# A change to a kernel

A Trainium2 kernel in raw Bass. Each change is traced through the code before it is run; then its result is given, and at the end why.

## The inputs

From the reference program:

~~~python
D_MODEL = 1024
BATCH = 1
SEQ = 1024
DEPTH = 2
GRID_W = 64
CTX_LEN = 256
EPS = 1e-6
NEG_INF = -1e30
LRU_WIDTH = D_MODEL
LRU_HEADS = 16
LRU_BLOCK = LRU_WIDTH // LRU_HEADS
LRU_C = 8.0
CONV_W = 4
CONV_LEFT = 2
FNET_WIDTH = D_MODEL
FNET_GROUPS = 8
FNET_GROUP_DIM = FNET_WIDTH // FNET_GROUPS
L0_IN_WIDTH = 2 * LRU_WIDTH + 2 * FNET_WIDTH
L0_MIX_WIDTH = LRU_WIDTH + FNET_WIDTH
HEAD_DIM = 64
N_Q_HEADS = D_MODEL // HEAD_DIM
N_KV_HEADS = 4
GQA_GROUP = N_Q_HEADS // N_KV_HEADS
Q_WIDTH = N_Q_HEADS * HEAD_DIM
KV_WIDTH = N_KV_HEADS * HEAD_DIM
L1_IN_WIDTH = 2 * Q_WIDTH + 2 * KV_WIDTH
WINDOW = 128
BLOCK = 128
ROPE_BASE = 10000.0
kernel_name = "hybrid_rglru_fourier_window_gqa_ctx_prefix"
_drawn_inputs = setup_inputs
def setup_inputs(seed: int = 0) -> dict:
    key = jax.random.key(seed)
    ks = jax.random.split(key, 32)
    f32 = jnp.float32
    d = D_MODEL
    def nrm(k, shape, s):
        return jax.random.normal(k, shape, f32) * s
    a0 = jax.random.uniform(ks[13], (2, LRU_WIDTH), f32, 0.9, 0.999)
    return {
        "x": nrm(ks[0], (BATCH, SEQ, d), 1.0),
        "c": nrm(ks[1], (BATCH, d), 1.0),
        "ctx": nrm(ks[2], (BATCH, CTX_LEN, d), 1.0),
        "c_ctx": nrm(ks[3], (d,), 1.0),
        "l0_w_mod": nrm(ks[4], (d, 3 * d), 0.5 * d ** -0.5),
        "l0_b_mod": nrm(ks[5], (3 * d,), 0.01),
        "l0_g_pre": 1.0 + nrm(ks[6], (d,), 0.05),
        "l0_g_post": 1.0 + nrm(ks[7], (d,), 0.05),
        "l0_w_in": nrm(ks[8], (d, L0_IN_WIDTH), d ** -0.5),
        "l0_w_conv": nrm(ks[9], (CONV_W, LRU_WIDTH), CONV_W ** -0.5),
        "l0_b_conv": nrm(ks[10], (LRU_WIDTH,), 0.01),
        "l0_w_a": nrm(ks[11], (2, LRU_HEADS, LRU_BLOCK, LRU_BLOCK), LRU_BLOCK ** -0.5),
        "l0_b_a": nrm(ks[12], (2, LRU_WIDTH), 0.01),
        "l0_w_x": nrm(ks[14], (2, LRU_HEADS, LRU_BLOCK, LRU_BLOCK), LRU_BLOCK ** -0.5),
        "l0_b_x": nrm(ks[15], (2, LRU_WIDTH), 0.01),
        "l0_lam": jnp.log(a0) - jnp.log1p(-a0),
        "l0_w_f": nrm(ks[16], (FNET_GROUPS, FNET_GROUP_DIM, FNET_GROUP_DIM), FNET_GROUP_DIM ** -0.5),
        "l0_b_f": nrm(ks[17], (FNET_WIDTH,), 0.01),
        "l0_w_out": nrm(ks[18], (L0_MIX_WIDTH, d), L0_MIX_WIDTH ** -0.5),
        "l1_w_mod": nrm(ks[19], (d, 3 * d), 0.5 * d ** -0.5),
        "l1_b_mod": nrm(ks[20], (3 * d,), 0.01),
        "l1_g_pre": 1.0 + nrm(ks[21], (d,), 0.05),
        "l1_g_post": 1.0 + nrm(ks[22], (d,), 0.05),
        "l1_w_in": nrm(ks[23], (d, L1_IN_WIDTH), d ** -0.5),
        "l1_sink": nrm(ks[24], (N_Q_HEADS,), 1.0),
        "l1_w_out": nrm(ks[25], (Q_WIDTH, d), Q_WIDTH ** -0.5),
    }
def setup_inputs(seed=0):
    import zlib
    import numpy as np
    out = dict(_drawn_inputs(seed))
    spreads = {}
    factors = {'l0_b_mod': 4.203,
     'l0_g_pre': 3.086,
     'l0_g_post': 3.997,
     'l0_b_conv': 7.328,
     'l0_b_a': 8.0,
     'l0_b_x': 8.0,
     'l0_b_f': 8.0,
     'l1_b_mod': 3.67,
     'l1_g_pre': 2.893,
     'l1_g_post': 3.944,
     'l1_sink': 64.0}
    for name, (base, spread) in spreads.items():
        noise = np.random.default_rng([zlib.crc32(name.encode()), seed]).standard_normal(out[name].shape)
        drawn = base * np.exp(spread * noise) if base else spread * noise
        out[name] = __import__('jax').numpy.asarray(drawn.astype(out[name].dtype))
    for name, factor in factors.items():
        out[name] = (out[name] * factor).astype(out[name].dtype)
    return out
~~~

## The kernel

This version passes the check below. Parts that the changes do not touch are left out, as marked.

~~~python
import numpy as np
from contextlib import ExitStack
import concourse.bass as bass
from concourse import mybir
F32 = mybir.dt.float32
F32R = mybir.dt.float32r
ALU = mybir.AluOpType
ACT = mybir.ActivationFunctionType
AX = mybir.AxisListType
P = 128
D = 1024
KT = D // P
N_LAT, N_CTX = 1024, 256
T = N_LAT + N_CTX
TT = T // P
LT = N_LAT // P
# ... lines 17 to 34 left out
ROWS = 5 * D
C_CONV, C_BCONV, C_BA, C_BX, C_LAM, C_BF, N_COLS = 0, 4, 5, 7, 9, 11, 12
C_HALF, C_KPOS, C_KNEG, C_KNEG2, ALL_COLS = 12, 16, 18, 20, 22
def v32(ap):
    return ap.bitcast(F32)
def with_semaphores(nc, a, stages):
    used = []
    def sem(name):
        used.append(nc.alloc_semaphore(name=name))
        return used[-1]
    a["sem"] = sem
# ... lines 46 to 48 left out
def layer0(nc, a):
    ctx = ExitStack()
    with ctx:
        def sb(name, shape, dt=F32):
            return ctx.enter_context(nc.sbuf_tensor(name, shape, dt))
        sem = a["sem"]
        h_hi, h_lo = sb("h_hi", [P, KT, T], F32R), sb("h_lo", [P, KT, T], F32R)
        cols = sb("cols", [P, ALL_COLS, KT])
        silu_c = sb("silu_c", [P, KT, 2])
# ... lines 58 to 61 left out
        setup(nc, a, work, cols, silu_c, gs, wraw, w_ld)
        mixers(nc, a, h_hi, h_lo, work, cols, silu_c, gs, wraw, w_ld)
def setup(nc, a, xT, cols, silu_c, gs, wraw, w_ld):
    ctx = ExitStack()
    with ctx:
        def sb(name, shape, dt=F32):
            return ctx.enter_context(nc.sbuf_tensor(name, shape, dt))
        sem = a["sem"]
        xt = sb("xt", [P, 2, D])
        junk = sb("junk", [P, D])
        xn = sb("xn", [P, 2, D])
        stat = sb("stat", [P, 3, TT])
        ident = sb("ident0", [P, P])
        cvec = sb("cvec", [P, KT, 2])
        th_c = sb("th_c", [P, KT, 2])
        wm = sb("wm", [P, 2, 3 * D])
        rows = sb("rows", [2, ROWS])
        mod = sb("mod", [2, 3 * D])
        sp_t = sb("sp_t", [P, 6, 2 * KT])
# ... lines 81 to 84 left out
        x_ld = [sem("x_loaded0"), sem("x_loaded1")]
# ... lines 86 to 89 left out
        thc, sc_ = sem("tanh_c"), sem("silu_c_done")
        modk, mrow, mtr, gsd = sem("mod_k_done"), sem("mod_row_done"), sem("mod_transposed"), sem("gs_done")
        spre, spost = sem("exp_lam_in"), sem("exp_lam")
# ... lines 93 to 97 left out
        def _(sp):
            sp.dma_start(cvec[:], a["cvec"]).then_inc(par, 16)
            sp.dma_start(rows[:], a["rows0"]).then_inc(par, 16)
            sp.dma_start(cols[:, 0:N_COLS, :], a["cols"]).then_inc(par, 16)
            sp.dma_start(ident[:], a["ident"]).then_inc(par, 16)
            for i in range(TT):
                if i >= 2:
                    sp.wait_ge(xs, i - 1)
                sp.dma_start(xt[:, i % 2, :], x_tile(i)).then_inc(x_ld[i % 2], 16)
                if i < KT:
                    if i >= 2:
                        sp.wait_ge(modk, i - 1)
                    sp.dma_start(wm[:, i % 2, :], a["wm0"][i * P:(i + 1) * P, :]).then_inc(wm_ld[i % 2], 16)
# ... lines 111 to 117 stand in the diff
        def _(act):
            act.wait_ge(par, 64)
            nc.scalar.activation(th_c[:], cvec[:], ACT.Tanh, scale=0.5).then_inc(thc, 1)
            act.wait_ge(spre, 1)
            nc.scalar.activation(sp_t[:, 1, :], sp_t[:, 0, :], ACT.Exp).then_inc(spost, 1)
            act.wait_ge(est, 1)
            for i in range(TT):
                act.wait_ge(x_ld[i % 2], 16 * (i // 2 + 1))
                nc.scalar.activation(junk[:], xt[:, i % 2, :], ACT.Square,
# ... lines 127 to 135 left out
            for h in range(2):
                act.wait_ge(tr, 2 * (TT - 1) + h + 1)
                nc.scalar.activation(xT[:, 4 * h:4 * h + 4, (TT - 1) * P:TT * P], pt[:, h, :, :],
                                     ACT.Copy).then_inc(te, 1)
        @blk.vector
        def _(dve):
            nc.vector.memset(eps[:], EPS).then_inc(est, 1)
            dve.wait_ge(par, 64)
            n = [0]
            def step(ins):
# ... lines 146 to 177 stand in the diff
                dve.wait_ge(rs, i + 1)
                if i >= 2:
# ... lines 180 to 185 stand in the diff
                                        rows[:, c * 512:(c + 1) * 512], ALU.add).then_inc(mrow, 1)
            for c in range(4):
                bias(c)
            dve.wait_ge(mrow, 4)
            nc.vector.scalar_tensor_tensor(out=mod[:, D:2 * D], in0=mod[:, D:2 * D], scalar=1.0,
                                           in1=rows[:, 3 * D:4 * D], op0=ALU.add, op1=ALU.mult).then_inc(mrow, 1)
# ... lines 192 to 201 stand in the diff
            for i in range(TT):
                pe.wait_ge(xs, i + 1)
                for h in range(2):
                    if i >= 1:
                        pe.wait_ge(te, 2 * (i - 1) + h + 1)
# ... lines 207 to 210 left out
                if i < KT:
                    pe.wait_ge(wm_ld[i % 2], 16 * (i // 2 + 1))
                    for c in range(6):
                        last = nc.tensor.matmul(pm[:, c * 512:(c + 1) * 512], silu_c[:, i, :],
                                                wm[:, i % 2, c * 512:(c + 1) * 512], start=(i == 0), stop=(i == KT - 1))
                    last.then_inc(modk, 1)
            pe.wait_ge(te, 2 * TT)
            pe.wait_ge(mrow, 5)
            for q in range(2 * KT):
                last = nc.tensor.transpose(pt[:, 0, 0, 2 * q:2 * q + 2], mod[:, q * P:(q + 1) * P], ident[0:2, 0:2])
# ... lines 221 to 223 left out
def mixers(nc, a, h_hi, h_lo, work, cols, silu_c, gs, wraw, w_ld):
    ctx = ExitStack()
    with ctx:
        def sb(name, shape, dt=F32):
            return ctx.enter_context(nc.sbuf_tensor(name, shape, dt))
        sem = a["sem"]
# ... lines 230 to 267 left out
        iu, om, sq, bt, hd, hs = sem("iu"), sem("one_minus_a2"), sem("root"), sem("b_ready"), sem("scan_done"), sem("h_sum")
# ... lines 269 to 332 left out
        def _(act):
# ... lines 334 to 341 left out
            def gates(t, d, first):
                for x in range(2):
                    dst = (A, B)[x]
                    if x == 0:
                        if d == 1:
                            act.wait_ge(hd, 2 * t + 1)
# ... lines 348 to 359 left out
                nc.scalar.activation(E[:, 0:T], A[:], ACT.Tanh, scale=cur[:, C_KPOS + d:C_KPOS + d + 1],
                                     bias=cur[:, C_KPOS + d:C_KPOS + d + 1]).then_inc(th, 1)
                nc.scalar.activation(C[:], A[:], ACT.Exp, scale=cur[:, C_KNEG2 + d:C_KNEG2 + d + 1],
                                     bias=cur[:, C_KNEG2 + d:C_KNEG2 + d + 1]).then_inc(e2, 1)
                act.wait_ge(e2, 2 * t + d + 1)
                act.wait_ge(th, 2 * t + d + 1)
                nc.scalar.activation(A[:], A[:], ACT.Exp, scale=cur[:, C_KNEG + d:C_KNEG + d + 1],
                                     bias=cur[:, C_KNEG + d:C_KNEG + d + 1]).then_inc(ea, 1)
# ... lines 368 to 375 left out
            def body(t, first, last):
# ... lines 377 to 434 left out
                act.wait_ge(hd, 2 * t + 2)
# ... lines 436 to 453 left out
        def _(dve):
            for k in range(KT):
                dve.wait_ge(hh, 2 * k + 2)
                for w, (at, n) in enumerate([(0, N_LAT), (N_LAT, N_CTX)]):
                    nc.vector.tensor_scalar(work[:, k, at:at + n], work[:, k, at:at + n], gs[:, 1, k, w:w + 1],
                                            gs[:, 0, k, w:w + 1], ALU.mult, ALU.add).then_inc(h32, 1)
                if k % 2 == 1:
                    dve.wait_ge(h32, 2 * k + 2)
                    nc.vector.tensor_tensor(h_lo[:, k, :], work[:, k, :], v32(h_hi[:, k, :]),
                                            ALU.subtract).then_inc(hl[1], 1)
            for i, (raw, at) in enumerate(tab_pieces):
                dve.wait_ge(tab_h, i + 1)
                nc.vector.tensor_tensor(tab_lo[:, at], raw, v32(tab_hi[:, at]), ALU.subtract).then_inc(tab_l, 1)
# ... lines 467 to 469 left out
            def body(t, first, last):
                if not first:
                    dve.wait_ge(us, t)
                nc.vector.tensor_scalar(cur[:], cols[:, :, t], 1.0, None, ALU.mult).then_inc(cu_, 1)
                dve.wait_ge(tap0, t + 1)
                for k in (1, 2):
                    nc.vector.scalar_tensor_tensor(out=E[:], in0=u_raw[:, k:k + CONV_N],
                                                   scalar=cur[:, C_CONV + k:C_CONV + k + 1], in1=E[:],
                                                   op0=ALU.mult, op1=ALU.add).then_inc(taps, 1)
# ... lines 479 to 481 left out
                for at, to, n in ((0, 0, N_LAT), (CTX_AT, N_LAT, N_CTX)):
                    nc.vector.scalar_tensor_tensor(out=u[:, to:to + n], in0=u_raw[:, at + 3:at + 3 + n],
                                                   scalar=cur[:, C_CONV + 3:C_CONV + 4], in1=E[:, at:at + n],
                                                   op0=ALU.mult, op1=ALU.add).then_inc(conv, 1)
# ... lines 486 to 506 left out
                tt(q(xf, 0), q(xf, 6), q(xf, 7), ALU.add).then_inc(bf2, 1)
                tt(q(xf, 1), q(xf, 6), q(xf, 7), ALU.subtract).then_inc(bf2, 1)
                stt(out=q(xf, 2), in0=q(fT, 1), scalar=s, in1=q(fT, 4), op0=ALU.mult, op1=ALU.add).then_inc(bf2, 1)
                stt(out=q(xf, 3), in0=q(fT, 0), scalar=s, in1=q(fT, 6), op0=ALU.mult, op1=ALU.add).then_inc(bf2, 1)
                dve.wait_ge(bf2, 4 * t + 4)
                stt(out=q(xf, 6), in0=q(fT, 1), scalar=-s, in1=q(fT, 4), op0=ALU.mult, op1=ALU.add).then_inc(bf3, 1)
                stt(out=q(xf, 7), in0=q(fT, 0), scalar=s, in1=q(fT, 6), op0=ALU.mult, op1=ALU.subtract).then_inc(bf3, 1)
# ... lines 514 to 516 left out
                tt(ab_lo[:], W4[:, 0:256], v32(ab_hi[:]), ALU.subtract).then_inc(abl, 1)
                def direction(d):
                    dve.wait_ge(gr, 12 * t + 6 * d + 6)
                    stt(out=B[:], in0=B[:], scalar=1.0, in1=u[:], op0=ALU.add, op1=ALU.mult).then_inc(iu, 1)
                    dve.wait_ge(th, 2 * t + d + 1)
                    dve.wait_ge(e2, 2 * t + d + 1)
                    stt(out=C[:], in0=C[:], scalar=1.0, in1=E[:, 0:T], op0=ALU.add, op1=ALU.mult).then_inc(om, 1)
                def scan(d):
# ... lines 525 to 529 left out
                    if d == 0:
                        if not first:
                            dve.wait_ge(mrs, 16 * t)
                        nc.vector.tensor_tensor_scan(H[:, N_LAT:T], A[:, N_LAT:T], B[:, N_LAT:T], 0.0,
                                                     ALU.mult, ALU.add).then_inc(cf, 1)
                        dve.wait_ge(cf, t + 1)
                        nc.vector.tensor_tensor_scan(H[:, 0:N_LAT], A[:, 0:N_LAT], B[:, 0:N_LAT], H[:, T - 1:T],
                                                     ALU.mult, ALU.add).then_inc(hd, 1)
                    else:
                        nc.vector.tensor_tensor_scan(rev(E), rev(A), rev(B), 0.0,
                                                     ALU.mult, ALU.add).then_inc(hd, 1)
                direction(0)
                scan(0)
                for c, (at, n) in enumerate(CHUNKS):
                    dve.wait_ge(tgf, 3 * t + c + 1)
                    stt(out=sgf[:, at:at + n], in0=sgf[:, at:at + n], scalar=1.0, in1=slab[:, c, 0:n],
                        op0=ALU.add, op1=ALU.mult).then_inc(sgfd, 1)
                direction(1)
                dve.wait_ge(pqh, t + 1)
                tt(pq_lo[:], Wf[:, 0:PQ_N], v32(pq_hi[:]), ALU.subtract).then_inc(pql, 1)
                scan(1)
                for c, (at, n) in enumerate(CHUNKS):
                    dve.wait_ge(tg, 3 * t + c + 1)
                    stt(out=B[:, at:at + n], in0=B[:, at:at + n], scalar=1.0, in1=slab[:, c, 0:n],
                        op0=ALU.add, op1=ALU.mult).then_inc(sg, 1)
# ... lines 555 to 559 left out
                tt(lat[:, 0:N_R, :], cu[:, 0:N_R, :], sv[:, 0:N_R, :], ALU.subtract).then_inc(yc, 1)
                for r in range(1, RAD - N_R + 1):
                    tt(lat[:, RAD - r, ::-1], cu[:, r, :], sv[:, r, :], ALU.add).then_inc(yc, 1)
                cx = xf[:, N_LAT:T].rearrange("p (k r) -> p r k", r=2)
                tt(cx, cu[:, N_R:N_R + 2, :], sv[:, N_R:N_R + 2, :], ALU.subtract).then_inc(yd, 1)
# ... lines 565 to 574 left out
        def _(pool):
            sub = nc.gpsimd.tensor_tensor
            def split_lo(t, j):
                pool.wait_ge(wh[j % 2], 2 * t + j // 2 + 1)
                sub(w_lo[:, j % 2].rearrange("p k n -> p (k n)"), wraw[:, j % 2, :],
                    v32(w_hi[:, j % 2].rearrange("p k n -> p (k n)")), ALU.subtract).then_inc(wl[j % 2], 1)
            def body(t, first, last):
# ... lines 582 to 584 left out
                sub(gw_lo[:], gw[:], v32(gw_hi[:]), ALU.subtract).then_inc(gwl, 1)
                pool.wait_ge(uh, t + 1)
                sub(u_lo[:], u[:], v32(u_hi[:]), ALU.subtract).then_inc(ul, 1)
                split_lo(t, SLAB_G)
                pool.wait_ge(yh, t + 1)
                sub(y_lo[:], xf[:], v32(y_hi[:]), ALU.subtract).then_inc(yl, 1)
                if not last:
                    split_lo(t + 1, SLAB_U)
                pool.wait_ge(hd, 2 * t + 2)
                sub(H[:], H[:], E[:, 0:T], ALU.add).then_inc(hs, 1)
            split_lo(0, SLAB_U)
            for k in range(0, KT, 2):
                pool.wait_ge(h32, 2 * k + 2)
                sub(h_lo[:, k, :], work[:, k, :], v32(h_hi[:, k, :]), ALU.subtract).then_inc(hl[0], 1)
# ... lines 599 to 721 left out
def out_projection0(nc, a, gs1, early, h1_ld, w1_ld):
    ctx = ExitStack()
    with ctx:
        def sb(name, shape, dt=F32):
            return ctx.enter_context(nc.sbuf_tensor(name, shape, dt))
        sem = a["sem"]
        K2 = 2 * KT
        wo_hi, wo_lo = sb("wo_hi", [P, K2, D], F32R), sb("wo_lo", [P, K2, D], F32R)
        mraw = sb("mraw", [P, 2, KT, P])
        m_hi, m_lo = (sb(n, [P, 2, 2, KT, P], F32R) for n in ("m_hi", "m_lo"))
        gpb = sb("gpb", [P, 2, D])
        xt = sb("xt2", [P, 2, D])
        x1 = sb("x1_tiles", [P, 2, D])
        xn = sb("xn2", [P, D])
        hb = sb("hb", [P, 2, KT, P])
# ... lines 737 to 744 left out
        m_ld, mh, ml = [sem("m_loaded0"), sem("m_loaded1")], [sem("m_hi0"), sem("m_hi1")], [sem("m_lo0"), sem("m_lo1")]
        x_ld = [sem("x2_loaded0"), sem("x2_loaded1")]
        half = [sem("y_half0"), sem("y_half1")]
        y1, y2, y3, yn, xd = sem("y_sum"), sem("y_root"), sem("y_rstd"), sem("y_scaled"), sem("x1_ready")
        z1, z2, z3, xnd = sem("x1_sum"), sem("x1_root"), sem("x1_rstd"), sem("xn2_ready")
# ... lines 750 to 755 stand in the diff
            return x1[0:2, q, :] if q < 2 else xn[0:2, :]
        hrow = [hb[:, i].rearrange("p k n -> p (k n)") for i in range(2)]
        brow = [hrow[0][0:2], hrow[1][0:2], junk[0:2, :], xt[0:2, 0, :], xt[0:2, 1, :]]
        wr = [x1[:, 0, :], x1[:, 1, :], hrow[0], hrow[1]]
        def loops(eng, body):
            body(0, 0, True, False)
            body(1, 1, False, False)
            with eng.Fori(1, LT // 2) as j:
                body(2 * j, 0, False, False)
# ... lines 765 to 770 stand in the diff
        def _(sp):
            def at(t):
                return t * P if isinstance(t, int) else sp.snap(t * P)
            def load_mix(t, h, first):
                n = at(t)
                if not first:
                    sp.wait_ge(ml[h], t)
                sp.dma_start(mraw[:, h], a["mixT"][h * KT:(h + 1) * KT, :, bass.ds(n, P)].rearrange("k p n -> p k n"))\
                    .then_inc(m_ld[h], 16)
            def load_x(t, s, first):
                n = at(t)
                if not first:
                    sp.wait_ge(xd, t - 1)
                sp.dma_start(xt[:, s, :], a["x"][bass.ds(n, P), :]).then_inc(x_ld[s], 16)
            def store(t, s):
                n = at(t)
# ... lines 787 to 793 stand in the diff
                    wait_low(sp, wol, k - 4)
                sp.dma_start(wr[k % 4], a["w_out0"][k * P:(k + 1) * P, :]).then_inc(wr_ld[k % 4], 16)
            load_w(0)
            load_mix(0, 0, True)
            load_w(1)
# ... lines 799 to 808 left out
            for q in range(3):
                sp.dma_start(mrow(q), a["mod1"].rearrange("w a b -> w (a b)")[:, q * D:(q + 1) * D]).then_inc(par, 16)
# ... lines 811 to 813 left out
            sp.dma_start(a["gp"][1], mrow(2)).then_inc(gst, 16)
# ... lines 815 to 825 left out
            for i in range(2):
                if i == 0:
                    sp.wait_ge(hst[0], 8 * TT)
                else:
                    sp.wait_ge(hst[1], 8 * (TT - 2))
                sp.dma_start(early[:, i, :].rearrange("p (k n) -> p k n", n=P), a["hT1"][i]).then_inc(h1_ld[i], 16)
            store(TT - 1, 1)
            for s in range(2):
                sp.wait_ge(xst[s], 8 * LT)
                sp.wait_ge(hst[s], 8 * TT)
            sp.wait_ge(gst, 16)
        @blk.scalar
        def _(act):
            def split(t, s, h):
                act.wait_ge(m_ld[h], 16 * t + 16)
                if not (isinstance(t, int) and t < 2):
                    act.wait_ge(half[h], t - 1)
                nc.scalar.activation(m_hi[:, s, h], mraw[:, h], ACT.Copy).then_inc(mh[h], 1)
            def epilogue(t, s, second):
                act.wait_ge(half[1], t + 1)
                nc.scalar.activation(junk[:], Y[:, s, :], ACT.Square, accum_out=st[:, 0, s:s + 1]).then_inc(y1, 1)
# ... lines 847 to 853 stand in the diff
                                     scale=1.0 / D).then_inc(z2, 1)
            split(0, 0, 0)
            act.wait_ge(es, 1)
            for k in range(K2):
                if k == 2:
                    split(0, 0, 1)
                act.wait_ge(wr_ld[k % 4], 16 * (k // 4 + 1))
                nc.scalar.activation(wo_hi[:, k, :], wr[k % 4], ACT.Copy).then_inc(woh, 1)
            def body(t, s, first, last):
                if not last:
                    split(t + 1, 1 - s, 0)
                    split(t + 1, 1 - s, 1)
                if not first:
                    epilogue(t - 1, 1 - s, True)
            loops(act, body)
            epilogue(TT - 1, 1, True)
        @blk.vector
        def _(dve):
            nc.vector.memset(eps[:], EPS).then_inc(es, 1)
            tt, stt = nc.vector.tensor_tensor, nc.vector.scalar_tensor_tensor
            for k in dve_share(K2):
                dve.wait_ge(woh, k + 1)
                tt(wo_lo[:, k, :], wr[k % 4], v32(wo_hi[:, k, :]), ALU.subtract).then_inc(wol[1], 1)
            dve.wait_ge(par, 160)
            for q in range(3):
                tt(mrow(q), mrow(q), brow[q], ALU.add).then_inc(r1, 1)
            dve.wait_ge(r1, 3)
            stt(out=mrow(1), in0=mrow(1), scalar=1.0, in1=brow[3], op0=ALU.add, op1=ALU.mult).then_inc(r2, 1)
            tt(mrow(2), mrow(2), brow[4], ALU.mult).then_inc(r2, 1)
            dve.wait_ge(mt, 1)
            nc.vector.tensor_copy(gs1[:].rearrange("p a k w -> p (a k w)"), TP[:, 0, 0:4 * KT]).then_inc(gsd, 1)
            def epilogue(t, s):
                w = 1 if is_ctx(t) else 0
                dve.wait_ge(y2, t + 1)
                nc.vector.reciprocal(st[:, 2, s:s + 1], st[:, 1, s:s + 1]).then_inc(y3, 1)
                dve.wait_ge(y3, t + 1)
                if isinstance(t, int) and t < 2:
                    dve.wait_ge(gst, 16)
                else:
# ... lines 893 to 898 stand in the diff
                if not (isinstance(t, int) and t == 0):
                    dve.wait_ge(tr, t)
                nc.vector.tensor_scalar(xn[:], x1[:, s, :], st[:, 5, s:s + 1], None, ALU.mult).then_inc(xnd, 1)
                dve.wait_ge(tr, t + 1)
                if not (isinstance(t, int) and t < 2):
# ... lines 904 to 909 stand in the diff
            loops(dve, body)
            epilogue(TT - 1, 1)
        @blk.gpsimd
        def _(pool):
            tt = nc.gpsimd.tensor_tensor
            def split(t, s, h):
                pool.wait_ge(mh[h], t + 1)
                tt(m_lo[:, s, h], mraw[:, h], v32(m_hi[:, s, h]), ALU.subtract).then_inc(ml[h], 1)
            split(0, 0, 0)
            for k in pool_share(K2):
                if k == 5:
                    split(0, 0, 1)
                pool.wait_ge(woh, k + 1)
                tt(wo_lo[:, k, :], wr[k % 4], v32(wo_hi[:, k, :]), ALU.subtract).then_inc(wol[0], 1)
            def epilogue(t, s):
                w = 1 if is_ctx(t) else 0
                pool.wait_ge(x_ld[s], 8 * (t - s) + 16)
                pool.wait_ge(yn, t + 1)
                tt(x1[:, s, :], x1[:, s, :], xt[:, s, :], ALU.add).then_inc(xd, 1)
                pool.wait_ge(gsd, 1)
                pool.wait_ge(hg, t + 1)
                tt(hb[:, s], hb[:, s], gs1[:, 0, :, w:w + 1].to_broadcast([P, KT, P]), ALU.add).then_inc(hd, 1)
            def body(t, s, first, last):
                if not last:
                    split(t + 1, 1 - s, 0)
                    split(t + 1, 1 - s, 1)
# ... lines 936 to 942 stand in the diff
                pe.wait_ge(par, 160)
                pe.wait_ge(r2, 2)
                for q in range(2 * KT):
                    last = nc.tensor.transpose(TP[:, 0, 2 * q:2 * q + 2],
                                               mrow(q // KT)[:, (q % KT) * P:(q % KT + 1) * P], ident[0:2, 0:2])
                last.then_inc(mt, 1)
            def product(t, s, first):
                for h in range(2):
                    pe.wait_ge(ml[h], t + 1)
                    if h == 0 and not (isinstance(t, int) and t < 2):
                        pe.wait_ge(yn, t - 1)
                    for k in range(KT):
                        if first:
                            wait_low(pe, wol, h * KT + k)
                        for n in (0, 512):
                            out = Y[:, s, n:n + 512]
                            w_hi, w_lo = wo_hi[:, h * KT + k, n:n + 512], wo_lo[:, h * KT + k, n:n + 512]
                            nc.tensor.matmul(out, m_hi[:, s, h, k, :], w_hi, start=(h == 0 and k == 0), stop=False)
                            nc.tensor.matmul(out, m_hi[:, s, h, k, :], w_lo, start=False, stop=False)
                            last = nc.tensor.matmul(out, m_lo[:, s, h, k, :], w_hi, start=False,
                                                    stop=(h == 1 and k == KT - 1))
                    last.then_inc(half[h], 1)
            def transposes(t, s):
                pe.wait_ge(xnd, t + 1)
                if isinstance(t, int) and t < 2:
                    pe.wait_ge(gsd, 1)
                else:
                    pe.wait_ge(hg, t - 1)
# ... lines 971 to 973 left out
            def body(t, s, first, last):
                product(t, s, first)
                if isinstance(t, int) and t == 1:
# ... lines 977 to 980 left out
            transposes(TT - 1, 1)
def projections1(nc, a, kd_hi, kd_lo, vs, early, h_ld, w_ld):
    ctx = ExitStack()
    with ctx:
        def sb(name, shape, dt=F32):
            return ctx.enter_context(nc.sbuf_tensor(name, shape, dt))
        sem = a["sem"]
# ... lines 988 to 1024 left out
        def _(sp):
# ... lines 1026 to 1042 left out
            for s in range(2):
                for ready, part, dst in ((rh, H, kd_hi), (rl, L, kd_lo)):
                    sp.wait_ge(ready, s + 1)
                    for c in range(2):
                        for v in range(2):
                            sp.dma_start(v32(dst[HEAD * v:HEAD * (v + 1), 2 * s + c, :]),
                                         v32(part[HEAD * c:HEAD * (c + 1), :])).then_inc(kst, 16)
            def store(t):
                for v, (ready, part) in enumerate(((rh, H), (rl, L))):
                    sp.wait_ge(ready, t + 3)
                    sp.dma_start(a["qT"][:, v, :, t, :].rearrange("b p n -> p b n"),
                                 v32(part[:, 0:N_LAT]).rearrange("p (b n) -> p b n", n=P)).then_inc(qst, 16)
# ... lines 1055 to 1068 left out
        def _(act):
            def split(j, use):
                act.wait_ge(w_ld[j], 16 * use + 16)
                nc.scalar.activation(w_hi[:, j].rearrange("p k n -> p (k n)"), wraw[j], ACT.Copy).then_inc(wh[j], 1)
# ... lines 1073 to 1124 left out
        def _(dve):
            tt = nc.vector.tensor_tensor
            for i in dve_share(TT):
                at = slice(i * P, (i + 1) * P)
                dve.wait_ge(hh, i + 1)
                tt(h_lo[:, :, at], h_tile(i), v32(h_hi[:, :, at]), ALU.subtract).then_inc(hl[1], 1)
            dve.wait_ge(par, 48)
            def rotate(ready, value, n):
# ... lines 1133 to 1140 left out
                tt(R[:, 0:N_LAT], C[:], Z[:], ALU.add).then_inc(ro, 1)
            rotate(kvr, 3, 0)
            rotate(kvr, 6, 1)
            for s in range(2):
                for g, (t0, n) in enumerate(V_GROUPS):
                    dve.wait_ge(vh, 3 * s + g + 1)
                    tt(v_part(s, t0, n, 1), v_psum(s, g, n), v32(v_part(s, t0, n, 0)), ALU.subtract).then_inc(vl, 1)
# ... lines 1148 to 1156 left out
        def _(pool):
            tt = nc.gpsimd.tensor_tensor
            def split(j, use):
                pool.wait_ge(wh[j], use + 1)
                tt(w_lo[:, j].rearrange("p k n -> p (k n)"), wraw[j],
                   v32(w_hi[:, j].rearrange("p k n -> p (k n)")), ALU.subtract).then_inc(wl[j], 1)
# ... lines 1163 to 1166 left out
            for i in pool_share(TT):
                at = slice(i * P, (i + 1) * P)
                pool.wait_ge(hh, i + 1)
                tt(h_lo[:, :, at], h_tile(i), v32(h_hi[:, :, at]), ALU.subtract).then_inc(hl[0], 1)
# ... lines 1171 to 1173 left out
            for s in range(2):
# ... lines 1175 to 1177 left out
                tt(L[:], R[:], v32(H[:]), ALU.subtract).then_inc(rl, 1)
            split(0, 2)
            split(1, 2)
            def body(t, first, last):
# ... lines 1182 to 1185 left out
                tt(L[:, 0:N_LAT], R[:, 0:N_LAT], v32(H[:, 0:N_LAT]), ALU.subtract).then_inc(rl, 1)
# ... lines 1187 to 1240 left out
def attention(nc, a, kd_hi, kd_lo, vs, wo, early, m_ld):
    ctx = ExitStack()
    with ctx:
        def sb(name, shape, dt=F32):
            return ctx.enter_context(nc.sbuf_tensor(name, shape, dt))
        sem = a["sem"]
# ... lines 1247 to 1293 left out
        def _(sp):
# ... lines 1295 to 1300 left out
            def load_v(b, s):
                sp.dma_start(v32(vw[:, s]), v32(vs[:, bass.ds(b - 1, 3)])).then_inc(v_ld[s], 16)
# ... lines 1303 to 1371 left out
        def _(dve):
# ... lines 1373 to 1380 left out
            def head(b, j):
# ... lines 1382 to 1384 left out
                nc.vector.tensor_tensor_reduce(
                    out=row(b, pr[:, u, h, :]), in0=S[:, j % 2, at:768], in1=m, scale=-SCALE, scalar=nsink[:, j:j + 1],
                    op0=ALU.add, op1=ALU.min, accum_out=nm[:, u, h:h + 1]).then_inc(td, 1)
            def reciprocals(b, j):
                u = j // 4
                dve.wait_ge(dn, 4 * b + u + 1)
                nc.vector.reciprocal(rden[:, u, :], den[:, u, :]).then_inc(rc, 1)
# ... lines 1392 to 1396 left out
            def body(b, s):
                for u in range(4):
                    for x in range(tiles(b)):
# ... lines 1400 to 1404 left out
                        tt(pt_lo[:, x, :], TB[:, n_par(b, u, x), :], v32(pt_hi[:, x, :]), ALU.subtract).then_inc(pl, 1)
# ... lines 1406 to 1411 left out
        def _(pool):
            def sinks(b, j):
                u = j // 4
                pool.wait_ge(td, 16 * b + j + 1)
                nc.gpsimd.tensor_tensor(es[:, u, :], nm[:, u, :], sink[:, 4 * u:4 * u + 4], ALU.add).then_inc(sa, 1)
            def unit(b, j):
                u = j // 4
                pool.wait_ge(se, 4 * b + u + 1)
                nc.gpsimd.tensor_tensor(den[:, u, :], es[:, u, :], rsum[:, u, :], ALU.add).then_inc(dn, 1)
                pool.wait_ge(rc, 4 * b + u + 1)
                rows = row(b, pr[:, u])
# ... lines 1423 to 1492 left out
def load_mixed(nc, a, t, oraw, graw, loaded):
    for part in range(2):
        for c in range(2):
            nc.sync.dma_start(oraw[HEAD * c:HEAD * (c + 1), part].rearrange("d (p h) n -> d p (h n)", p=2),
# ... lines 1497 to 1499 left out
def out_projection1(nc, a, wo, early, m_ld):
    ctx = ExitStack()
    with ctx:
        def sb(name, shape, dt=F32):
            return ctx.enter_context(nc.sbuf_tensor(name, shape, dt))
        sem = a["sem"]
        wo_hi, wo_lo = sb("wo1_hi", [P, KT, D], F32R), sb("wo1_lo", [P, KT, D], F32R)
        oraw = [early[:, 0:2].rearrange("p a (k n) -> p a k n", n=P), sb("o_raw", [P, 2, KT, P])[:]]
        graw = [early[:, 2].rearrange("p (k n) -> p k n", n=P), sb("g_raw", [P, KT, P])[:]]
        m_hi, m_lo = sb("m1_hi", [P, 2, KT, P], F32R), sb("m1_lo", [P, 2, KT, P], F32R)
        gpb = sb("gpb1", [P, D])
        xt = sb("xt5", [P, 2, D])
        out = sb("out_tiles", [P, 2, D])
        junk = sb("junk5", [P, D])
        st = sb("st5", [P, 3, 2])
        eps = sb("eps5", [P, 1])
# ... lines 1516 to 1522 stand in the diff
        y1, y2, y3, yn, xd = sem("y1_sum"), sem("y1_root"), sem("y1_rstd"), sem("y1_scaled"), sem("out_ready")
        ost, es = [sem("out_stored0"), sem("out_stored1")], sem("eps5_set")
        blk = ctx.enter_context(nc.Block())
        def loops(eng, body):
            body(0, 0, True, False)
            body(1, 1, False, False)
            with eng.Fori(1, LT // 2 - 1) as j:
                body(2 * j, 0, False, False)
                body(2 * j + 1, 1, False, False)
            body(LT - 2, 0, False, False)
            body(LT - 1, 1, False, True)
        def is_early(t):
            return isinstance(t, int) and t < 2
        @blk.sync
        def _(sp):
            def load(t, s):
                if not is_early(t):
                    sp.wait_ge(ml, t - 1)
                if not (isinstance(t, int) and t == 0):
                    load_mixed(nc, a, t, oraw[s], graw[s], m_ld[s])
                if not is_early(t):
# ... lines 1544 to 1550 stand in the diff
            load(1, 1)
            def body(t, s, first, last):
                if not first and not last:
                    load(t + 1, 1 - s)
                if not first:
                    store(t - 1, 1 - s)
            loops(sp, body)
            store(LT - 1, 1)
            for s in range(2):
                sp.wait_ge(ost[s], 8 * LT)
        @blk.scalar
        def _(act):
            def split(t, s):
                act.wait_ge(md, t + 1)
                if not is_early(t):
                    act.wait_ge(yd, t - 1)
                nc.scalar.activation(m_hi[:, s], oraw[s][:, 0], ACT.Copy).then_inc(mh, 1)
            def epilogue(t, s):
                act.wait_ge(yd, t + 1)
                nc.scalar.activation(junk[:], Y[:, s, :], ACT.Square, accum_out=st[:, 0, s:s + 1]).then_inc(y1, 1)
                act.wait_ge(y1, t + 1)
                nc.scalar.activation(st[:, 1, s:s + 1], st[:, 0, s:s + 1], ACT.Sqrt, bias=eps[:, 0:1],
                                     scale=1.0 / D).then_inc(y2, 1)
            nc.scalar.activation(wo_hi[:, 0, :], wo[:, 0, :], ACT.Copy).then_inc(woh, 1)
            split(0, 0)
            for k in range(1, KT):
                nc.scalar.activation(wo_hi[:, k, :], wo[:, k, :], ACT.Copy).then_inc(woh, 1)
            split(1, 1)
            act.wait_ge(es, 1)
            def body(t, s, first, last):
                if not first:
                    epilogue(t - 1, 1 - s)
                    if not last:
                        split(t + 1, 1 - s)
            loops(act, body)
            epilogue(LT - 1, 1)
        @blk.vector
        def _(dve):
            tt, stt = nc.vector.tensor_tensor, nc.vector.scalar_tensor_tensor
            nc.vector.memset(eps[:], EPS).then_inc(es, 1)
            def mix(t, s):
                dve.wait_ge(m_ld[s], 40 * (t - s) + 80)
                tt(oraw[s][:, 0], oraw[s][:, 0], oraw[s][:, 1], ALU.add).then_inc(os_, 1)
                dve.wait_ge(os_, t + 1)
                stt(out=oraw[s][:, 0], in0=oraw[s][:, 0], scalar=0.5, in1=graw[s], op0=ALU.mult, op1=ALU.mult)\
                    .then_inc(md, 1)
            def epilogue(t, s):
                dve.wait_ge(y2, t + 1)
                nc.vector.reciprocal(st[:, 2, s:s + 1], st[:, 1, s:s + 1]).then_inc(y3, 1)
                dve.wait_ge(y3, t + 1)
                if not is_early(t):
                    dve.wait_ge(ost[s], 8 * (t - s))
                stt(out=out[:, s, :], in0=Y[:, s, :], scalar=st[:, 2, s:s + 1], in1=gpb[:], op0=ALU.mult,
                    op1=ALU.mult).then_inc(yn, 1)
            mix(0, 0)
            for k in dve_share(KT):
                dve.wait_ge(woh, k + 1)
                tt(wo_lo[:, k, :], wo[:, k, :], v32(wo_hi[:, k, :]), ALU.subtract).then_inc(wol[1], 1)
            mix(1, 1)
            dve.wait_ge(par, 16)
            def body(t, s, first, last):
                if not first:
                    epilogue(t - 1, 1 - s)
                    if not last:
# ... lines 1615 to 1620 stand in the diff
            def split(t, s):
                pool.wait_ge(mh, t + 1)
                tt(m_lo[:, s], oraw[s][:, 0], v32(m_hi[:, s]), ALU.subtract).then_inc(ml, 1)
            def epilogue(t, s):
                pool.wait_ge(x_ld[s], 8 * (t - s) + 16)
                pool.wait_ge(yn, t + 1)
                tt(out[:, s, :], out[:, s, :], xt[:, s, :], ALU.add).then_inc(xd, 1)
            split(0, 0)
            for k in pool_share(KT):
                pool.wait_ge(woh, k + 1)
                tt(wo_lo[:, k, :], wo[:, k, :], v32(wo_hi[:, k, :]), ALU.subtract).then_inc(wol[0], 1)
            split(1, 1)
            def body(t, s, first, last):
                if not first:
                    epilogue(t - 1, 1 - s)
# ... lines 1636 to 1642 stand in the diff
                pe.wait_ge(ml, t + 1)
                if not is_early(t):
                    pe.wait_ge(yn, t - 1)
                for k in range(KT):
                    if first:
                        wait_low(pe, wol, k)
                    for n in (0, 512):
                        o = Y[:, s, n:n + 512]
                        w_hi, w_lo = wo_hi[:, k, n:n + 512], wo_lo[:, k, n:n + 512]
                        nc.tensor.matmul(o, m_hi[:, s, k, :], w_hi, start=(k == 0), stop=False)
                        nc.tensor.matmul(o, m_hi[:, s, k, :], w_lo, start=False, stop=False)
                        l = nc.tensor.matmul(o, m_lo[:, s, k, :], w_hi, start=False, stop=(k == KT - 1))
# ... lines 1655 to 1658 left out
def tables():
# ... lines 1660 to 1662 left out
    for key, at in TAB_AT.items():
        if isinstance(key, str):
# ... lines 1665 to 1691 left out
def build(nc, a):
    def layer1():
        with ExitStack() as ctx:
# ... lines 1695 to 1697 left out
                return [a["sem"](f"{name}{i}") for i in range(n)]
            early = sb("early", [P, 3, D])
            h_ld, w_ld, m_ld = sems("h1_loaded", 4), sems("w1_loaded", 2), sems("o_loaded", 2)
            gs1 = sb("gs1", [P, 2, KT, 2])
# ... lines 1702 to 1710 left out
def kernel(**inputs):
# ... lines 1712 to 1718 left out
    def rows(layer):
# ... lines 1720 to 1762 left out
~~~

## The check

Each version is built for the chip and then run in the instruction-level simulator with its race detector on. The run must end, and the outputs must be finite and agree with the reference within bounds. A version can fail by a data race, a semaphore race, a deadlock, NaN or inf, wrong values, a read of memory that it has not written, or a refusal by the build. The simulator fills memory that was never written with NaN and refuses most reads of bytes that still belong to an earlier tile.

## Change 1, to the kernel above

~~~diff
--- before.py
+++ after.py
@@ -111,7 +111,7 @@
             for j in range(2):
                 sp.dma_start(wraw[:, j, :], a["w_in0"][j]).then_inc(w_ld[j], 16)
                 sp.wait_ge(w_ld[j], 16)
-            sp.wait_ge(mrow, 9)
+            sp.wait_ge(mrow, 8)
             sp.dma_start(a["gp"][0], mod[:, 2 * D:3 * D]).then_inc(gst, 16)
             sp.wait_ge(gst, 16)
         @blk.scalar
@@ -146,32 +146,33 @@
                 n[0] += 1
                 ins.then_inc(kstep, 1)
                 dve.wait_ge(kstep, n[0])
+            dve.wait_ge(thc, 1)
+            step(nc.vector.scalar_tensor_tensor(out=silu_c[:], in0=th_c[:], scalar=1.0, in1=cvec[:],
+                                                op0=ALU.add, op1=ALU.mult))
+            nc.vector.tensor_scalar(silu_c[:], silu_c[:], 0.5, None, ALU.mult).then_inc(sc_, 1)
             lam = cols[:, C_LAM:C_LAM + 2, :].rearrange("p a k -> p (a k)")
             step(nc.vector.tensor_scalar(sp_t[:, 2, :], lam, -1.0, None, ALU.mult))
             nc.vector.tensor_tensor(sp_t[:, 0, :], sp_t[:, 2, :], lam, ALU.min).then_inc(spre, 1)
             step(nc.vector.tensor_scalar(cols[:, C_HALF:C_HALF + 4, :].rearrange("p a k -> p (a k)"),
                                          cols[:, C_BA:C_BA + 4, :].rearrange("p a k -> p (a k)"),
                                          0.5, None, ALU.mult))
-            dve.wait_ge(spost, 1)
-            step(nc.vector.tensor_scalar(sp_t[:, 3, :], sp_t[:, 1, :], 2.0, None, ALU.add))
-            step(nc.vector.reciprocal(sp_t[:, 3, :], sp_t[:, 3, :]))
-            step(nc.vector.tensor_tensor(sp_t[:, 3, :], sp_t[:, 1, :], sp_t[:, 3, :], ALU.mult))
-            step(nc.vector.tensor_tensor(sp_t[:, 4, :], sp_t[:, 3, :], sp_t[:, 3, :], ALU.mult))
-            step(nc.vector.tensor_scalar(sp_t[:, 5, :], sp_t[:, 4, :], 1.0 / 17, 1.0 / 15, ALU.mult, ALU.add))
-            for q in (13, 11, 9, 7, 5, 3, 1):
-                step(nc.vector.tensor_tensor(sp_t[:, 5, :], sp_t[:, 5, :], sp_t[:, 4, :], ALU.mult))
-                step(nc.vector.tensor_scalar(sp_t[:, 5, :], sp_t[:, 5, :], 1.0 / q, None, ALU.add))
-            step(nc.vector.scalar_tensor_tensor(out=sp_t[:, 5, :], in0=sp_t[:, 5, :], scalar=2.0,
-                                                in1=sp_t[:, 3, :], op0=ALU.mult, op1=ALU.mult))
-            step(nc.vector.scalar_tensor_tensor(out=sp_t[:, 5, :], in0=sp_t[:, 2, :], scalar=0.0,
-                                                in1=sp_t[:, 5, :], op0=ALU.max, op1=ALU.add))
-            for at, f in ((C_KPOS, 4.0), (C_KNEG, -4.0), (C_KNEG2, -8.0)):
-                step(nc.vector.tensor_scalar(cols[:, at:at + 2, :].rearrange("p a k -> p (a k)"), sp_t[:, 5, :], f, None,
-                                             ALU.mult))
-            dve.wait_ge(thc, 1)
-            step(nc.vector.scalar_tensor_tensor(out=silu_c[:], in0=th_c[:], scalar=1.0, in1=cvec[:],
-                                                op0=ALU.add, op1=ALU.mult))
-            nc.vector.tensor_scalar(silu_c[:], silu_c[:], 0.5, None, ALU.mult).then_inc(sc_, 1)
+            def softplus_and_rates():
+                dve.wait_ge(spost, 1)
+                step(nc.vector.tensor_scalar(sp_t[:, 3, :], sp_t[:, 1, :], 2.0, None, ALU.add))
+                step(nc.vector.reciprocal(sp_t[:, 3, :], sp_t[:, 3, :]))
+                step(nc.vector.tensor_tensor(sp_t[:, 3, :], sp_t[:, 1, :], sp_t[:, 3, :], ALU.mult))
+                step(nc.vector.tensor_tensor(sp_t[:, 4, :], sp_t[:, 3, :], sp_t[:, 3, :], ALU.mult))
+                step(nc.vector.tensor_scalar(sp_t[:, 5, :], sp_t[:, 4, :], 1.0 / 17, 1.0 / 15, ALU.mult, ALU.add))
+                for q in (13, 11, 9, 7, 5, 3, 1):
+                    step(nc.vector.tensor_tensor(sp_t[:, 5, :], sp_t[:, 5, :], sp_t[:, 4, :], ALU.mult))
+                    step(nc.vector.tensor_scalar(sp_t[:, 5, :], sp_t[:, 5, :], 1.0 / q, None, ALU.add))
+                step(nc.vector.scalar_tensor_tensor(out=sp_t[:, 5, :], in0=sp_t[:, 5, :], scalar=2.0,
+                                                    in1=sp_t[:, 3, :], op0=ALU.mult, op1=ALU.mult))
+                step(nc.vector.scalar_tensor_tensor(out=sp_t[:, 5, :], in0=sp_t[:, 2, :], scalar=0.0,
+                                                    in1=sp_t[:, 5, :], op0=ALU.max, op1=ALU.add))
+                for at, f in ((C_KPOS, 4.0), (C_KNEG, -4.0), (C_KNEG2, -8.0)):
+                    step(nc.vector.tensor_scalar(cols[:, at:at + 2, :].rearrange("p a k -> p (a k)"), sp_t[:, 5, :], f, None,
+                                                 ALU.mult))
             for i in range(TT):
                 dve.wait_ge(rt, i + 1)
                 nc.vector.reciprocal(stat[:, 2, i:i + 1], stat[:, 1, i:i + 1]).then_inc(rs, 1)
@@ -180,6 +181,8 @@
                     dve.wait_ge(tr, 2 * (i - 1))
                 nc.vector.tensor_scalar(xn[:, i % 2, :], xt[:, i % 2, :], stat[:, 2, i:i + 1], None,
                                         ALU.mult).then_inc(xs, 1)
+                if i == TT // 2:
+                    softplus_and_rates()
             dve.wait_ge(modk, KT)
             def bias(c):
                 nc.vector.tensor_tensor(mod[:, c * 512:(c + 1) * 512], pm[:, c * 512:(c + 1) * 512],
@@ -192,10 +195,10 @@
             for c in (4, 5):
                 bias(c)
             dve.wait_ge(mrow, 7)
+            nc.vector.tensor_tensor(mod[:, 2 * D:3 * D], mod[:, 2 * D:3 * D], rows[:, 4 * D:5 * D],
+                                    ALU.mult).then_inc(mrow, 1)
             dve.wait_ge(mtr, 1)
             nc.vector.tensor_copy(gs[:].rearrange("p a k w -> p (a k w)"), pm_cols(pt)).then_inc(gsd, 1)
-            nc.vector.tensor_tensor(mod[:, 2 * D:3 * D], mod[:, 2 * D:3 * D], rows[:, 4 * D:5 * D],
-                                    ALU.mult).then_inc(mrow, 2)
         @blk.tensor
         def _(pe):
             pe.wait_ge(sc_, 1)
@@ -750,6 +753,7 @@
         tr, hg, hd = sem("xn_transposed"), sem("h_gained"), sem("h_ready")
         xst, hst = [sem("x1_stored0"), sem("x1_stored1")], [sem("h_stored0"), sem("h_stored1")]
         gst = sem("gp1_stored")
+        xd_last, hd_last = sem("x1_ready_last"), sem("h_ready_last")
         r1, r2, mt, gsd, es = sem("mod1_rows"), sem("mod1_gain"), sem("mod1_transposed"), sem("gs1_done"), sem("eps2_set")
         blk = ctx.enter_context(nc.Block())
         def mrow(q):
@@ -765,6 +769,8 @@
                 body(2 * j + 1, 1, False, False)
             body(LT, 0, False, False)
             body(LT + 1, 1, False, True)
+        def is_last(t):
+            return isinstance(t, int) and t == TT - 1
         def is_ctx(t):
             return isinstance(t, int) and t >= LT
         @blk.sync
@@ -787,7 +793,10 @@
                 if not is_ctx(t):
                     sp.wait_ge(xd, t + 1)
                     sp.dma_start(a["x1"][bass.ds(n, P), :], x1[:, s, :]).then_inc(xst[s], 16)
-                sp.wait_ge(hd, t + 1)
+                if is_last(t):
+                    sp.wait_ge(hd_last, 1)
+                else:
+                    sp.wait_ge(hd, t + 1)
                 sp.dma_start(a["hT1"][t], hb[:, s]).then_inc(hst[s], 16)
             def load_w(k):
                 if k >= 4:
@@ -847,7 +856,10 @@
                 act.wait_ge(y1, t + 1)
                 nc.scalar.activation(st[:, 1, s:s + 1], st[:, 0, s:s + 1], ACT.Sqrt, bias=eps[:, 0:1],
                                      scale=1.0 / D).then_inc(y2, 1)
-                act.wait_ge(xd, t + 1)
+                if is_last(t):
+                    act.wait_ge(xd_last, 1)
+                else:
+                    act.wait_ge(xd, t + 1)
                 nc.scalar.activation(junk[:], x1[:, s, :], ACT.Square, accum_out=st[:, 3, s:s + 1]).then_inc(z1, 1)
                 act.wait_ge(z1, t + 1)
                 nc.scalar.activation(st[:, 4, s:s + 1], st[:, 3, s:s + 1], ACT.Sqrt, bias=eps[:, 0:1],
@@ -893,6 +905,10 @@
                     dve.wait_ge(xst[s], 8 * (t - s))
                 stt(out=x1[:, s, :], in0=Y[:, s, :], scalar=st[:, 2, s:s + 1], in1=gpb[:, w, :], op0=ALU.mult,
                     op1=ALU.mult).then_inc(yn, 1)
+                if is_last(t):
+                    dve.wait_ge(x_ld[s], 8 * (t - s) + 16)
+                    dve.wait_ge(yn, TT)
+                    tt(x1[:, s, :], x1[:, s, :], xt[:, s, :], ALU.add).then_inc(xd_last, 1)
                 dve.wait_ge(z2, t + 1)
                 nc.vector.reciprocal(st[:, 5, s:s + 1], st[:, 4, s:s + 1]).then_inc(z3, 1)
                 dve.wait_ge(z3, t + 1)
@@ -904,6 +920,9 @@
                     dve.wait_ge(hst[s], 8 * (t - s))
                 tt(hb[:, s], TP[:, s, :].rearrange("p (k n) -> p k n", n=P),
                    gs1[:, 1, :, w:w + 1].to_broadcast([P, KT, P]), ALU.mult).then_inc(hg, 1)
+                if is_last(t):
+                    dve.wait_ge(hg, TT)
+                    tt(hb[:, s], hb[:, s], gs1[:, 0, :, w:w + 1].to_broadcast([P, KT, P]), ALU.add).then_inc(hd_last, 1)
             def body(t, s, first, last):
                 if not first:
                     epilogue(t - 1, 1 - s)
@@ -936,7 +955,6 @@
                 if not first:
                     epilogue(t - 1, 1 - s)
             loops(pool, body)
-            epilogue(TT - 1, 1)
         @blk.tensor
         def _(pe):
             def modulation_columns():
@@ -1516,7 +1534,7 @@
         Y = ctx.enter_context(nc.psum_tensor("Y1", [P, 2, D], F32))
         par = sem("out1_par")
         woh, wol = sem("wo1_hi_done"), [sem("wo1_lo_pool"), sem("wo1_lo_dve")]
-        os_ = sem("o_summed")
+        os_, xd_last = sem("o_summed"), sem("out_ready_last")
         md, mh, ml = sem("mixed1"), sem("m1_hi_done"), sem("m1_lo_done")
         x_ld = [sem("x5_loaded0"), sem("x5_loaded1")]
         yd = sem("y1_product")
@@ -1544,7 +1562,10 @@
                     sp.wait_ge(xd, t - 1)
                 sp.dma_start(xt[:, s, :], a["x1"][bass.ds(t * P, P), :]).then_inc(x_ld[s], 16)
             def store(t, s):
-                sp.wait_ge(xd, t + 1)
+                if isinstance(t, int) and t == LT - 1:
+                    sp.wait_ge(xd_last, 1)
+                else:
+                    sp.wait_ge(xd, t + 1)
                 sp.dma_start(a["out"][0, bass.ds(t * P, P), :], out[:, s, :]).then_inc(ost[s], 16)
             load(0, 0)
             sp.dma_start(gpb[:], a["gp"][1, 0:1].partition_broadcast(P)).then_inc(par, 16)
@@ -1615,6 +1636,9 @@
                         mix(t + 1, 1 - s)
             loops(dve, body)
             epilogue(LT - 1, 1)
+            dve.wait_ge(x_ld[1], 8 * LT)
+            dve.wait_ge(yn, LT)
+            tt(out[:, 1, :], out[:, 1, :], xt[:, 1, :], ALU.add).then_inc(xd_last, 1)
         @blk.gpsimd
         def _(pool):
             tt = nc.gpsimd.tensor_tensor
@@ -1636,7 +1660,6 @@
                     if not last:
                         split(t + 1, 1 - s)
             loops(pool, body)
-            epilogue(LT - 1, 1)
         @blk.tensor
         def _(pe):
             def body(t, s, first, last):
~~~

### Trace

1. The hunks in order.
- Setup, sync: the wait before the `a["gp"][0]` store goes from `mrow` 9 to 8.
- Setup, vector: the `silu_c` pair moves ahead of the `lam` work. The softplus chain (`sp_t` 3 to 5, `cols` from C_KPOS) becomes `softplus_and_rates()`, called inside the tile loop at `i == TT // 2`.
- Setup, vector tail: the product into `mod[:, 2*D:3*D]` moves ahead of the `mtr` wait and adds 1 instead of 2.
- `out_projection0`: new `xd_last`, `hd_last` and `is_last`. The final store and the scalar epilogue wait on them, vector does both final adds, and gpsimd loses `epilogue(TT - 1, 1)`.
- `out_projection1`: new `xd_last`. The final store waits on it, vector does the last add into `out[:, 1, :]`, and gpsimd loses `epilogue(LT - 1, 1)`.

2. Count of `mrow`. `bias(0..3)` gives 4, the `scalar_tensor_tensor` on `mod[:, D:2*D]` gives 5, and `bias(4)`, `bias(5)` give 7. After `dve.wait_ge(mrow, 7)` the product gives 8. The total is 8, so `sp.wait_ge(mrow, 8)` is reachable, and only the product can supply the eighth. A 9 left behind would have hung, but the diff changes it. The PE wait of 5 is untouched.

3. Can the moved product disturb the PE? The transposes read `mod[:, q * P:(q + 1) * P]` for q 0 to 15, which is columns 0 to 2047. The product touches 2048 to 3071, and the bytes are disjoint. Its own inputs come from `bias(4)` and `bias(5)`, closed by the wait for 7. `rows` was loaded under `par` 64. The product touches no PSUM. The `gs` copy still waits for `mtr`.

4. The `gs` copy is now the last vector instruction of setup. Does anything after it need completion that the product used to imply? It increments `gsd`, for which no waiter in setup is printed. The later reader that is printed is vector in `mixers`, after the block ends and after `dve.wait_ge(hh, 2 * k + 2)`. How the block end orders this is not printed either. A small residue of doubt stays here, with no printed line showing a missing order.

5. Moved `silu_c`. Scalar does `wait_ge(par, 64)`, then Tanh with `thc`, and only then `wait_ge(spre, 1)`. Vector waits `thc` 1 before it makes `spre`. Tanh needs nothing from vector, so no cycle forms. `cvec` is under `par` 64, which vector has waited. The first instruction goes through `step`, so the in-place halving reads finished data. PE's `sc_` wait comes from the halving.

6. Softplus inside the loop. TT = 10, so the call is at i = 5, once. `n[0]` counts in traced order: the silu step is 1, the negation of `lam` 2, C_HALF 3, and the chain continues from 4 with each wait equal to its own count. Nothing else printed increments `kstep`. `spost` is raised by the Exp before scalar enters its tile loop, so the wait at i = 5 depends on no tile. The chain stands after `xs` has reached 6, so sync, PE and scalar may finish tile 5 meanwhile.
Are its inputs still alive? `sp_t[:, 1]` is written by Exp once, `sp_t[:, 2]` by the stepped negation once. The loop uses `stat`, `xt` and `xn`, which are other tensors. The first printed reader of the rate columns is `cur` from `cols[:, :, t]` in `mixers`, on vector, and each write was waited by `step`.

7. `out_projection0`, trips. `loops` runs t = 0, 1, then j = 1 to 3 for t = 2 to 7, then 8 and 9. In the body at t = 9 gpsimd does `epilogue(8, 0)`; `xd` and `hd` end at 9. Which printed waits want 10? `load_x` asks for `xd` t - 1, at most 8. `store(9, 1)` skips `xd` because `is_ctx(9)` holds, and takes `hd_last`. Scalar `epilogue(9, 1)` takes `xd_last`. Scalar `epilogue(8, 0)` wants `xd` 9, which gpsimd still gives. Register-valued t makes `is_last` false. Part of the sync body is left out; the printed helpers hold no other such wait.

8. Last tile, first add. `stt` writes `x1[:, 1, :]` after `xst[1]` reaches 8 * 8 = 64, the stores of tiles 1, 3, 5 and 7. The add waits `x_ld[1]` for 8 * 8 + 16 = 80, which is five loads (1, 3, 5, 7, 9), and `yn` 10, which has ten increments with the `stt` just above as tenth. So both the same-engine read after write and the DMA read are ordered. The gpsimd read of `xt[:, 1]` for tile 7 precedes load 9 through `xd` 8.
Then `xd_last` lets scalar square `x1`, and `z1`, `z2` reach 10. Vector's `dve.wait_ge(z2, t + 1)` makes the later read of `x1` for `xn` ordered after the add. Could this be circular? Scalar raises `y2` before waiting for `xd_last`, and vector adds before waiting for `z2`, so no.

9. Last tile, second add. The multiply into `hb[:, 1]` raises `hg` to 10, and `dve.wait_ge(hg, TT)` covers it. Who guarantees `gs1[:, 0]` for vector, which has no `gsd` wait? The vector copy writes all of `gs1`. PE waits `gsd` 1 at t < 2 before transposing, and vector waits `tr`, so the copy is complete long before. The store takes `hd_last`. The earlier store of this slot, tile 7, is covered by `hst[1]` at 64. The early reload waits `hst[1]` 8 * 8 = 64, which four stores supply before store 9 is issued. Operands are SBUF fp32 from partition 0, legal on vector, and `tt` is defined in that block.

10. `out_projection1`. LT = 8: t = 0, 1, then 2 to 5, then 6 and 7. gpsimd ends with `epilogue(6, 0)`, so `xd` is 7. `load(7, 1)` wants 6, `store(6, 0)` wants 7, and `store(7, 1)` takes `xd_last`. Vector waits `x_ld[1]` 64, four loads of 16 (1, 3, 5, 7), and `yn` 8, eight epilogues. `out[:, 1, :]` was freed by `ost[1]` 48, the stores of 1, 3 and 5. The final sync wait of 64 per slot is still met. Nothing on scalar waits for `xd` here, and `ml` still reaches 8.

11. New semaphores: three, each with one increment of 1 and waits for 1. The freeing lines of `with_semaphores` are left out, and the Trainium skill's "The Big Picture" page gives 256 per core. The total cannot be formed here, but growth is small.

12. Weighing. Every changed count matches its increments, and each removed gpsimd tail has its waits replaced. The riskiest new access is vector's in-place add on `x1[:, 1, :]`, closed by `dve.wait_ge(yn, TT)` with `dve.wait_ge(x_ld[s], 8 * (t - s) + 16)`. Remaining doubt is the unprinted block end after the `gs` copy. The forecast is a pass.

Verdict before the run: it passes the check (chance of passing: 93 in 100).

### Result

The version passed the check.

## Why change 1 passed

A near version failed with a semaphore race:

~~~text
SemaphoreRace: DVE (I-3358) increments semaphore 137:h_ready from 9 to 10 and is not ordered after SP (I-3074)'s wait for it >= 9, which can be met by Pool (I-3447) (incremented it to 9) and also by this update: on hardware the wait may pass after either.
~~~

From that version to this one (the hunks that bear on the fault; 9 others are left out):

~~~diff
--- before.py
+++ after.py
@@ -754,4 +754,5 @@
         xst, hst = [sem("x1_stored0"), sem("x1_stored1")], [sem("h_stored0"), sem("h_stored1")]
         gst = sem("gp1_stored")
+        xd_last, hd_last = sem("x1_ready_last"), sem("h_ready_last")
         r1, r2, mt, gsd, es = sem("mod1_rows"), sem("mod1_gain"), sem("mod1_transposed"), sem("gs1_done"), sem("eps2_set")
         blk = ctx.enter_context(nc.Block())
@@ -793,5 +794,8 @@
                     sp.wait_ge(xd, t + 1)
                     sp.dma_start(a["x1"][bass.ds(n, P), :], x1[:, s, :]).then_inc(xst[s], 16)
-                sp.wait_ge(hd, t + 1)
+                if is_last(t):
+                    sp.wait_ge(hd_last, 1)
+                else:
+                    sp.wait_ge(hd, t + 1)
                 sp.dma_start(a["hT1"][t], hb[:, s]).then_inc(hst[s], 16)
             def load_w(k):
@@ -918,5 +923,5 @@
                 if is_last(t):
                     dve.wait_ge(hg, TT)
-                    tt(hb[:, s], hb[:, s], gs1[:, 0, :, w:w + 1].to_broadcast([P, KT, P]), ALU.add).then_inc(hd, 1)
+                    tt(hb[:, s], hb[:, s], gs1[:, 0, :, w:w + 1].to_broadcast([P, KT, P]), ALU.add).then_inc(hd_last, 1)
             def body(t, s, first, last):
                 if not first:
~~~

The riskiest part is moving tile 9's final add from Pool to vector, since tile 8's add stays on Pool. The near version let both engines raise `hd`. In it `store(8, 0)` waits for `hd` 9. Pool's add for tile 8 is meant to supply the ninth increment, and vector's add for tile 9 the tenth.

Before its add, vector waits for `hg`, `tr` and `hst[1]` at 64 (the stores of tiles 1, 3, 5 and 7). None of these follows SP's `hd` 9 wait or Pool's ninth increment. If vector came first, 8 + 1 would satisfy the wait while Pool's add into `hb[:, 0]` was unfinished. That order was not run. The message names exactly this pair of updates: Pool's to 9 and DVE's from 9 to 10. The message points to the rule: an increment that could also meet a wait must be ordered after that wait or after the increments that the wait counts.

Here the add does `.then_inc(hd_last, 1)`, and only the last store takes `sp.wait_ge(hd_last, 1)`. `hd` therefore has Pool as its only writer and ends at 9. Before the change Pool made all ten increments, in tile order.

On a chip. No chip run of this version is shown, and a pass in the simulator leaves that open.

The trace in hindsight. The forecast was right. Steps 7, 9 and 11 decided it: `hd` ends at 9, the last store takes `hd_last`, and each new semaphore has one increment. The trace never asked whether vector's increment could have met SP's wait for 9, and step 12 called the add on `x1[:, 1, :]` the riskiest access instead. Steps 4, 7 and 11 met things that are not printed: the block end, part of the sync body, and the semaphore total. The pass settles those doubts for the simulator only.

To carry over. When the last trip's work moves to another engine, check for each semaphore it raises whether an earlier wait on that semaphore could be met by the new engine's increment. If no chain of waits orders the increment after that wait or after the increments that it counts, look for a separate semaphore with its own waiter.
